# Transformer encoder with three attention kinds and gated feed-forward in float32

A Trainium2 kernel in raw Bass, and a series of changes to it. Each change is traced through the code, then its result is given.

Each engine runs its own instruction stream, and the streams meet only through counting semaphores, most of whose targets are computed from the layer `l` and the step. Weights come in as units of up to eight tiles into two `raw` slots; `act` rounds them to `w_hi`, the vector engine forms `w_lo`, and `times` multiplies the high and low parts into a PSUM `pair`. Attention runs as a loop of ticks over `jobs`: scores, bias and maximum, exponentials, turning the probabilities, multiplying by the values, and scaling, with each stage a fixed number of ticks behind the first. Many buffers share bytes at different times: the setup tables lie under `k_rows`, and `proj` lies under `ff_hi`. `pool` adds up the squares for the norms, issues the bias and cache DMAs, and masks the bias tables.

## The inputs

The reference program's inputs, by name, type and shape:

~~~text
x_prompt: float32 [1, 512, 1024]
x_sample: float32 [1, 64, 1024]
cache_a_k: float32 [2, 1, 128, 2, 64]
cache_a_v: float32 [2, 1, 128, 2, 64]
cache_b_k: float32 [2, 1, 256, 4, 128]
cache_b_v: float32 [2, 1, 256, 4, 128]
cache_c_k: float32 [2, 1, 256, 4, 64]
cache_c_v: float32 [2, 1, 256, 4, 64]
norm_attn: float32 [2, 1024]
w_in: float32 [2, 1024, 2816]
sinks_a: float32 [2, 4]
lam_q1: float32 [2, 64]
lam_k1: float32 [2, 64]
lam_q2: float32 [2, 64]
lam_k2: float32 [2, 64]
subln_b: float32 [2, 128]
rel_bias_c: float32 [2, 257, 4]
t5_table: float32 [32, 8]
w_out: float32 [2, 1024, 1024]
norm_ffn: float32 [2, 1024]
w_gate: float32 [2, 1024, 2816]
w_up: float32 [2, 1024, 2816]
w_down: float32 [2, 2816, 1024]
norm_final: float32 [1024]
~~~

## The kernel

This version passes the check below. Parts that the changes do not touch are left out, as marked.

~~~python
from contextlib import ExitStack
import concourse.bass as bass
from concourse import mybir
F32 = mybir.dt.float32
F32R = mybir.dt.float32r
ALU = mybir.AluOpType
ACT = mybir.ActivationFunctionType
AX_X = mybir.AxisListType.X
P = 128
CHUNK = 64
HD = 64
NEG_INF = -1e30
LAM_INIT = [0.2, 0.8 - 0.6 * 2.718281828459045 ** -0.3]
BACK = 384
WIDE = BACK + P
ROW = WIDE + P
UNIT = 8
class Job:
    def __init__(self, kind, head, block):
        self.kind, self.head, self.block = kind, head, block
        self.sample = block == 4
        self.rows = 64 if self.sample else P
# ... lines 23 to 35 left out
def encoder(nc, ins, outs, bias_rows_dram):
    DEPTH, D, _ = ins["w_in"].shape
    S = ins["x_prompt"].shape[1]
    TS = ins["x_sample"].shape[1]
    T = S + TS
    KD = D // P
    FF = ins["w_gate"].shape[2] // P
    NIN = ins["w_in"].shape[2] // P
    H2 = T // 2
    ST = S // P
    assert (S, TS, KD, NIN, FF) == (512, 64, 8, 22, 22)
    DOWN_SIZES = [8, 8, 6]
# ... lines 48 to 50 left out
    UNITS = DN0 + len(DOWN_SIZES) * KD
    SLOTS = 2
# ... lines 53 to 56 left out
    NJ = len(jobs)
# ... lines 58 to 62 left out
    NS = tiles
    for g, (_, js) in enumerate(groups):
        for j in js:
            j.group, j.last = g, j is js[-1]
    for what in (True, False):
        done = 0
        for j in jobs:
            if j.on_act == what:
                done += 2 if j.sample else 1
            if what:
                j.act_copies = done
            else:
                j.dve_copies = done
    ACT_COPIES, DVE_COPIES = jobs[-1].act_copies, jobs[-1].dve_copies
    NG = len(groups)
    TICKS = 7
    ctx = ExitStack()
    with ctx:
        used = []
        def sb_at(name, shape, offset, dt=F32):
            size = 4
            for n in shape[1:]:
                size *= n
            used.append(offset + size)
            return nc.alloc_sbuf_tensor_at(name, shape, dt, offset=BASE + offset)
        BASE = -(-nc.sbuf_base // 64) * 64
        TB = 4 * T
# ... lines 90 to 96 left out
        RS0 = MC0 + 4 * WIDE * 4
        AC0 = RS0 + TB
        SM0 = AC0 + 2 * TB
        x = sb_at("x", [P, KD, T], X0)
        ff_hi = sb_at("ff_hi", [P, FF, T], ACT0, F32R)
        ff_lo = sb_at("ff_lo", [P, FF, T], ACT0 + FF * TB, F32R)
        proj = sb_at("proj", [P, NIN, T], ACT0)
        mix_hi = sb_at("mix_hi", [P, KD, T], ACT0 + NIN * TB, F32R)
        mix_lo = sb_at("mix_lo", [P, KD, T], ACT0 + (NIN + KD) * TB, F32R)
        k_rows = sb_at("k_rows", [P, 5, 7 * P], ACT0 + NIN * TB)
        kcT = sb_at("kcT", [P, 13, P], ACT0 + (NIN + 2 * KD) * TB)
        vc = sb_at("vc", [P, 13 * P], ACT0 + (NIN + 2 * KD) * TB + 13 * P * 4)
        x_rows = sb_at("x_rows", [P, 5, D], ACT0)
        TAB0 = ACT0 + NIN * TB
        sel_t5 = sb_at("sel_t5", [32, ROW], TAB0)
        sel_c = sb_at("sel_c", [P, 2, ROW], TAB0 + ROW * 4)
        rows_t5 = sb_at("rows_t5", [8, ROW], TAB0 + 3 * ROW * 4)
        rows_c = sb_at("rows_c", [4 * DEPTH, ROW], TAB0 + 4 * ROW * 4)
        t5 = sb_at("t5", [32, 8], TAB0 + 5 * ROW * 4)
        rel = sb_at("rel", [P, 2, DEPTH, 4], TAB0 + 5 * ROW * 4 + 64)
        lam_in = sb_at("lam_in", [P, 4, DEPTH, HD], TAB0 + 5 * ROW * 4 + 256)
        lam_pr = sb_at("lam_pr", [P, DEPTH, 2, HD], TAB0 + 5 * ROW * 4 + 256 + 4 * DEPTH * HD * 4)
        gain_rows = sb_at("gain_rows", [(2 * DEPTH + 1) * KD + DEPTH, P],
                          TAB0 + 5 * ROW * 4 + 256 + 6 * DEPTH * HD * 4)
        xg_hi = sb_at("xg_hi", [P, KD, T], XG0, F32R)
        xg_lo = sb_at("xg_lo", [P, KD, T], XG0 + KD * TB, F32R)
        v_rows = sb_at("v_rows", [P, 5, 7 * P], XG0)
        p0 = XG0 + 5 * 7 * P * 4
        NPR, NPT = 6, 2
        probs = [sb_at(f"probs{i}", [P, WIDE], p0 + i * WIDE * 4) for i in range(NPR)]
        kc_rows = sb_at("kc_rows", [P, 13 * P], p0)
        probsT = [sb_at(f"probsT{i}", [P, 4, P], p0 + (NPR + i) * WIDE * 4) for i in range(NPT)]
        o_rows = [sb_at("o_rows0", [P, 5, P], p0 + (NPR + NPT) * WIDE * 4), sb_at("o_rows1", [P, 5, P], AC0)]
        y_rows = [sb_at(f"y_rows{i}", [P, D], XG0 + i * D * 4) for i in range(5)]
        raw = [sb_at(f"raw{i}", [P, UNIT, P], RING0 + i * UNIT * P * 4) for i in range(SLOTS)]
# ... lines 132 to 143 left out
        def small(name, shape):
            t = sb_at(name, shape, place[0])
            place[0] = -(-used[-1] // 32) * 32
            return t
# ... lines 148 to 168 left out
        pair = [ctx.enter_context(nc.psum_tensor(f"pair{i}", [P, 2, 512], F32)) for i in range(4)]
        bank = [pair[i // 2][:, i % 2, :] for i in range(8)]
        def halves(t):
            return t.rearrange("p (a b) -> p a b", a=2)
        def sem(name):
            return ctx.enter_context(nc.semaphore(name))
# ... lines 175 to 245 left out
        NORMS = 2
        def units_of(w):
            return w.rearrange("l (k p) (u c) -> l u p k c", p=P, c=P)
# ... lines 249 to 255 left out
        def layers(eng, body):
            for l in range(DEPTH):
                body(l)
# ... lines 259 to 264 left out
            def load(j, g, src, n=UNIT):
                sp.wait_ge(w_lo_ready, g + 1)
                sp.dma_start(raw[j][:, 0:n, :], src).then_inc(raw_landed[j], 16)
# ... lines 268 to 287 left out
        LANDS = UNITS // 2 + 1
        def landed(eng, l, j, pos):
            eng.wait_ge(raw_landed[j], 16 * (LANDS * l + pos // 2 + 2))
        @block.gpsimd
        def _(pool):
# ... lines 293 to 306 left out
            def squares(norm, first_wait):
                if first_wait is not None:
                    pool.wait_ge(sq_total, first_wait)
                pool.memset(sq_sum[:], 0.0).then_inc(sq_zeroed, 1)
                pool.wait_ge(sq_zeroed, norm + 1)
                with pool.Fori(0, KD) as m:
                    pool.wait_ge(sq_ready, KD * norm + m + 1)
                    pool.wait_ge(sq_added, KD * norm + m + 1)
                    pool.tensor_tensor(sq_sum[:], sq_sum[:], sq[:], ALU.add).then_inc(sq_added, 1)
                pool.wait_ge(sq_added, KD * (norm + 1) + 1)
            pool.sem_inc(sq_added, 1)
            squares(0, None)
            pool.wait_ge(rows_ready, 4)
            pool.dma_start(bias_rows_dram[0:8], rows_t5[:].unsqueeze(1).broadcast_to([8, P, ROW]))\
                .then_inc(bias_stored, 16)
            pool.dma_start(bias_rows_dram[8:8 + 4 * DEPTH],
                           rows_c[:].unsqueeze(1).broadcast_to([4 * DEPTH, P, ROW])).then_inc(bias_stored, 16)
            flat = bias_rows_dram.rearrange("i p r -> i (p r)")
            skewed = flat[:, P - 1:P - 1 + P * (ROW - 1)].rearrange("i (p c) -> p i c", c=ROW - 1)
            pool.wait_ge(bias_stored, 32)
            pool.dma_start(bias_b[:], skewed[:, 4:8, 0:WIDE]).then_inc(bias_t5_landed, 16)
            pool.dma_start(bias_a[:], skewed[:, 0:4, BACK - P:WIDE]).then_inc(bias_t5_landed, 16)
            pool.wait_ge(bias_t5_landed, 32)
            pool.memset(bias_b[0:64, :, WIDE - 64:WIDE], 8 * NEG_INF).then_inc(bias_t5_ready, 1)
            pool.memset(bias_a[0:64, :, 2 * P - 64:2 * P], 8 * NEG_INF).then_inc(bias_t5_ready, 1)
            pool.memset(bias_a[64:P, :, 0:64], 8 * NEG_INF).then_inc(bias_t5_ready, 1)
            def layer(l):
                pool.wait_ge(unit_done, UNITS * l + SLOTS)
                pool.dma_start(vc[:, 0:P], ins["cache_a_v"][l, 0].rearrange("p h d -> p (h d)"))\
                    .then_inc(vc_landed, 16)
                pool.dma_start(vc[:, P:9 * P].rearrange("p (r c) -> p r c", r=2),
                               ins["cache_b_v"][l, 0].rearrange("(r p) h d -> p r (h d)", p=P)).then_inc(vc_landed, 16)
                pool.dma_start(vc[:, 9 * P:13 * P].rearrange("p (r c) -> p r c", r=2),
                               ins["cache_c_v"][l, 0].rearrange("(r p) h d -> p r (h d)", p=P)).then_inc(vc_landed, 16)
                if l:
                    pool.wait_ge(ff_lo_ready, FF * l)
                pool.dma_start(bias_c[:], skewed[:, 8 + 4 * l:12 + 4 * l, 0:WIDE]).then_inc(bias_c_landed, 16)
                pool.wait_ge(bias_c_landed, 16 * l + 16)
                pool.memset(bias_c[0:64, :, WIDE - 64:WIDE], 8 * NEG_INF).then_inc(bias_c_ready, 1)
                pool.wait_ge(unit_done, UNITS * l + OUT0 + SLOTS)
                pool.dma_start(kc_rows[:, P:9 * P].rearrange("p (r c) -> p r c", r=2),
                               ins["cache_b_k"][l, 0].rearrange("(r p) h d -> p r (h d)", p=P)).then_inc(kc_landed, 16)
                pool.dma_start(kc_rows[:, 9 * P:13 * P].rearrange("p (r c) -> p r c", r=2),
                               ins["cache_c_k"][l, 0].rearrange("(r p) h d -> p r (h d)", p=P)).then_inc(kc_landed, 16)
                pool.dma_start(kc_rows[:, 0:P], ins["cache_a_k"][l, 0].rearrange("p h d -> p (h d)"))\
                    .then_inc(kc_landed, 16)
                for rows, ready, which in ((k_rows, k_rows_ready, "k"), (v_rows, v_rows_ready, "v")):
                    pool.wait_ge(ready, 14 * (l + 1))
                    def put(dst, src):
                        pool.dma_start(dst, src).then_inc(kv_stored, 16)
# ... lines 357 to 383 left out
        def copy_out(copy, j, done):
            full = sum(w == P for _, _, w in j.keys)
            src = bank[3 + j.n % 2].rearrange("p (t c) -> p t c", c=P)
            dst = probsT[j.n % NPT]
            copy(dst[:, 0:full, 0:j.rows], src[:, 0:full, 0:j.rows]).then_inc(done, 1)
            if j.sample:
                copy(dst[0:64, full, 0:j.rows], src[0:64, full, 0:j.rows]).then_inc(done, 1)
        def wait_probs_copied(eng, l, j):
            if j.on_act:
                eng.wait_ge(copied_act, ACT_COPIES * l + j.act_copies)
            else:
                eng.wait_ge(copied_dve, DVE_COPIES * l + j.dve_copies)
        @block.scalar
        def _(act):
            act.dma_start(t5[:], ins["t5_table"]).then_inc(tables_landed, 16)
            act.dma_start(sel_t5[:], ins["sel_t5"]).then_inc(tables_landed, 16)
            act.dma_start(sel_c[:], ins["sel_c"].rearrange("a p r -> p a r")).then_inc(tables_landed, 16)
            for l in range(DEPTH):
                act.dma_start(rel[:, :, l, :], ins["rel_bias_c"][l, 1:2 * P + 1].rearrange("(a p) h -> p a h", p=P))\
# ... lines 403 to 406 left out
            for n, name in enumerate(("lam_q1", "lam_k1", "lam_q2", "lam_k2")):
                act.dma_start(lam_in[:, n].rearrange("p l d -> p (l d)"),
                              ins[name].rearrange("l d -> (l d)").unsqueeze(0).broadcast_to([P, DEPTH * HD]))\
                    .then_inc(tables_landed, 16)
            act.wait_ge(gains_turned, 1)
            nc.scalar.activation(gains[:], bank[7][:, 0:(2 * DEPTH + 1) * KD + DEPTH], ACT.Copy)\
                .then_inc(gains_ready, 1)
            def split_hi(l, j, pos, n=UNIT):
                landed(act, l, j, pos)
                act.wait_ge(unit_done, UNITS * l + pos + j + 1)
                nc.scalar.activation(w_hi[j][:, 0:n, :], raw[j][:, 0:n, :], ACT.Copy).then_inc(w_hi_ready, 1)
            def feed(norm, m):
                act.wait_ge(x_ready, KD * norm + m + 1)
                nc.scalar.activation(xg_hi[:, m, :], x[:, m, :], ACT.Copy,
                                     scale=gains[:, norm * KD + m:norm * KD + m + 1]).then_inc(x_hi_ready, 1)
                act.wait_ge(sq_added, KD * norm + m + 1)
                nc.scalar.activation(sq[:], x[:, m, :], ACT.Square).then_inc(sq_ready, 1)
            def root(norm, src):
                act.wait_ge(sq_total, norm + 1)
                nc.scalar.activation(halves(rstd[:]), src, ACT.Sqrt, bias=eps6[:, 0:1], scale=1.0 / D)\
                    .then_inc(rms_ready, 1)
            act.wait_ge(gains_ready, 1)
            act.wait_ge(consts_ready, 5)
            for m in range(KD):
                feed(0, m)
            act.wait_ge(rows5_done, 2)
            nc.scalar.activation(rows_t5[:, 0:512], bank[4][0:8, :], ACT.Copy, scale=8.0).then_inc(rows_ready, 1)
            nc.scalar.activation(rows_t5[:, 512:ROW], bank[5][0:8, 0:ROW - 512], ACT.Copy, scale=8.0)\
                .then_inc(rows_ready, 1)
            act.wait_ge(rowsc_done, 2)
            nc.scalar.activation(rows_c[:, 0:512], bank[6][0:4 * DEPTH, :], ACT.Copy, scale=8.0)\
                .then_inc(rows_ready, 1)
            nc.scalar.activation(rows_c[:, 512:ROW], bank[7][0:4 * DEPTH, 0:ROW - 512], ACT.Copy, scale=8.0)\
                .then_inc(rows_ready, 1)
            act.wait_ge(lam_step, 4)
            nc.scalar.activation(lam_e[:], lam_s[:], ACT.Exp).then_inc(lam_exp, 1)
            def exps(l, j):
                act.wait_ge(shift_ready, NJ * l + j.n + 1)
                for m in range(j.maps):
                    s = j.s0 + m
                    pr = probs[s % NPR]
                    nc.scalar.activation(pr[0:j.rows, 0:j.width], pr[0:j.rows, 0:j.width], ACT.Exp,
                                         bias=shift[0:j.rows, s:s + 1], scale=0.125,
                                         accum_out=total[0:j.rows, s:s + 1]).then_inc(exp_done, 1)
                if j.kind == "A":
                    a = j.n - (NJ - 20)
                    nc.scalar.activation(sink_e[0:j.rows, a:a + 1], sinks8[0:j.rows, l, j.head:j.head + 1], ACT.Exp,
                                         bias=shift[0:j.rows, s:s + 1], scale=0.125).then_inc(sink_done, 1)
            def copy_probs(l, j):
                if not j.on_act:
                    return
                act.wait_ge(turned, NJ * l + j.n + 1)
                copy_out(nc.scalar.copy, j, copied_act)
            def o_squares(l, j):
                if j.kind != "B":
                    return
                act.wait_ge(o_ready, NJ * l + j.n + 1)
                o = o_rows[j.group % 2][0:j.rows, j.block, :]
                c = 5 * j.head + j.block
                nc.scalar.activation(bank[5 + j.n % 2][0:j.rows, 0:P], o, ACT.Square,
                                     accum_out=o_sq[0:j.rows, c:c + 1]).then_inc(o_sq_ready, 1)
            def mix_hi_out(l, g, part):
                act.wait_ge(mix_turned, 2 * (NG * l + g) + part + 1)
                m = groups[g][0]
                a, b = (0, S) if part == 0 else (S, T)
                if g == 0 and part == 0:
                    act.wait_ge(kv_stored, 16 * (12 * l + 12))
                nc.scalar.activation(mix_hi[:, m, a:b], bank[7][:, 0:b - a], ACT.Copy,
                                     scale=mix_scale[:, l, m:m + 1]).then_inc(mix_hi_ready, 1)
            def layer(l):
                split_hi(l, 0, IN0)
                split_hi(l, 1, IN0)
                root(NORMS * l, pair[2][:, :, 0:H2])
                with act.Fori(1, NIN // 2) as i:
                    for j in range(2):
                        split_hi(l, j, IN0 + 2 * i)
                split_hi(l, 0, OUT0)
                act.wait_ge(bias_stored, 32)
                for n in range(7):
                    act.wait_ge(rows_turned, 14 * l + 2 * n + 2)
                    src = pair[2 + n % 2]
                    nc.scalar.copy(k_rows[:, 0:ST, n * P:(n + 1) * P], src[:, 0, :].rearrange("p (t c) -> p t c", c=P))\
                        .then_inc(k_rows_ready, 1)
                    nc.scalar.copy(k_rows[0:TS, ST, n * P:(n + 1) * P], src[0:TS, 1, 0:P]).then_inc(k_rows_ready, 1)
                for n in range(4):
                    act.wait_ge(kc_turned, 4 * l + n + 1)
                    k = min(4, 13 - 4 * n)
                    nc.scalar.copy(kcT[:, 4 * n:4 * n + k, :],
                                   bank[4 + n][:, 0:k * P].rearrange("p (t c) -> p t c", c=P)).then_inc(kcT_ready, 1)
                for i in range(NJ + TICKS):
                    if i < NJ:
                        exps(l, jobs[i])
                    if 0 <= i - 2 < NJ:
                        copy_probs(l, jobs[i - 2])
                    if 0 <= i - 4 < NJ:
                        o_squares(l, jobs[i - 4])
                    if 0 <= i - 6 < NJ and jobs[i - 6].last:
                        mix_hi_out(l, jobs[i - 6].group, 0)
                        mix_hi_out(l, jobs[i - 6].group, 1)
                def out_step(i, j):
                    if j == 0:
                        split_hi(l, 1, OUT0 + 2 * i)
                    else:
                        split_hi(l, 0, OUT0 + 2 * i + 2)
                    feed(NORMS * l + 1, 2 * i + j)
                for m in range(KD):
                    out_step(m // 2, m % 2)
                def gu_step(f, i, last=False):
                    split_hi(l, 1, GU0 + 2 * f)
                    if f is first_f:
                        root(NORMS * l + 1, pair[2][:, :, 0:H2])
                    split_hi(l, 0, GU0 + 2 * f + 2)
                    act.wait_ge(gate_ready, FF * l + f + 1)
                    nc.scalar.activation(gate[i][:], gate[i][:], ACT.Silu).then_inc(silu_ready, 1)
                    act.wait_ge(prod_ready, FF * l + f + 1)
                    nc.scalar.activation(ff_hi[:, f, :], gate[i][:], ACT.Copy).then_inc(ff_hi_ready, 1)
                first_f = 0
# ... lines 524 to 526 left out
                with act.Fori(1, FF // 2) as i:
                    gu_step(2 * i, 0)
                    gu_step(2 * i + 1, 1)
                def down_step(i, last):
                    for n in range(6):
                        if not (last and n == 5):
                            split_hi(l, (n + 1) % 2, DN0 + 6 * i + (n + 1) // 2 * 2, DOWN_SIZES[(n + 1) % 3])
                        if n % 3 == 2:
                            feed(NORMS * l + 2, 2 * i + n // 3)
# ... lines 536 to 550 left out
        def _(dve):
# ... lines 552 to 554 left out
                nc.vector.tensor_copy(x[:, k, 0:S], pair[k % 2][:, 0, :])
                nc.vector.tensor_copy(x[:, k, S:T], pair[k % 2][:, 1, 0:TS]).then_inc(x_ready, 1)
            def split_lo(l, j, pos, n=UNIT):
                dve.wait_ge(w_hi_ready, UNITS * l + pos + j + 1)
                nc.vector.tensor_tensor(w_lo[j][:, 0:n, :], raw[j][:, 0:n, :], w_hi[j][:, 0:n, :].bitcast(F32),
                                        ALU.subtract).then_inc(w_lo_ready, 1)
            def feed(norm, m):
                dve.wait_ge(x_hi_ready, KD * norm + m + 1)
                nc.vector.scalar_tensor_tensor(out=xg_lo[:, m, :], in0=x[:, m, :],
                                               scalar=gains[:, norm * KD + m:norm * KD + m + 1],
                                               in1=xg_hi[:, m, :].bitcast(F32), op0=ALU.mult, op1=ALU.subtract)\
                    .then_inc(x_lo_ready, 1)
            def inverse_root(norm):
                dve.wait_ge(rms_ready, norm + 1)
                nc.vector.reciprocal(rstd[:], rstd[:]).then_inc(rstd_ready, 1)
                dve.wait_ge(rstd_ready, norm + 1)
            for m in range(KD):
                feed(0, m)
            dve.wait_ge(tables_landed, 16 * (8 + DEPTH))
            for l in range(DEPTH):
                for n in range(2):
                    nc.vector.tensor_tensor_reduce(lam_pr[:, l, n, :], lam_in[:, 2 * n, l, :],
                                                   lam_in[:, 2 * n + 1, l, :], 1.0, 0.0, ALU.mult, ALU.add,
                                                   lam_s[:, l, n:n + 1]).then_inc(lam_step, 1)
            nc.vector.tensor_scalar(sinks8[:], sinks[:], 8.0, None, ALU.mult).then_inc(lam_step, 1)
            dve.wait_ge(gains_ready, 1)
# ... lines 581 to 592 left out
            LAM_STEPS = 6 + 5 * DEPTH
            def proj_out(l, j, u):
                dve.wait_ge(unit_done, UNITS * l + IN0 + u + SLOTS + 1)
                nc.vector.tensor_tensor(halves(proj[:, u, :]), pair[j][:, :, 0:H2], halves(rstd[:]), ALU.mult)\
                    .then_inc(proj_ready, 1)
            def add_bias(l, j):
                for m in range(j.maps):
                    s = j.s0 + m
                    dve.wait_ge(scores_done, NS * l + s + 1)
                    if s == 0:
                        dve.wait_ge(kc_turned, 4 * l + 4)
                    if s >= NPR:
                        dve.wait_ge(turned, NJ * l + users[s - NPR] + 1)
                    bias = {"A": bias_a, "B": bias_b, "C": bias_c}[j.kind]
                    least = sinks8[0:j.rows, l, j.head:j.head + 1] if j.kind == "A" else -3e38
                    nc.vector.tensor_tensor_reduce(
                        probs[s % NPR][0:j.rows, 0:j.width], bank[s % 3][0:j.rows, 0:j.width],
                        bias[0:j.rows, j.head, j.bias0:j.bias0 + j.width], 1.0, least, ALU.add, ALU.max,
                        top[0:j.rows, s:s + 1]).then_inc(biased, 1)
                dve.wait_ge(biased, NS * l + j.s0 + j.maps)
                nc.vector.tensor_scalar(shift[0:j.rows, j.s0:j.s0 + j.maps], top[0:j.rows, j.s0:j.s0 + j.maps],
                                        -0.125, None, ALU.mult).then_inc(shift_ready, 1)
            def weigh(l, j):
                cols = slice(j.s0, j.s0 + j.maps)
                dve.wait_ge(exp_done, NS * l + j.s0 + j.maps)
                if j.kind == "A":
                    a = j.n - (NJ - 20)
                    dve.wait_ge(sink_done, 20 * l + a + 1)
                    nc.vector.tensor_tensor(total[0:j.rows, cols], total[0:j.rows, cols], sink_e[0:j.rows, a:a + 1],
                                            ALU.add).then_inc(sink_added, 1)
                    dve.wait_ge(sink_added, 20 * l + a + 1)
                nc.vector.reciprocal(inv[0:j.rows, cols], total[0:j.rows, cols]).then_inc(inv_ready, 1)
                if j.kind == "B":
                    dve.wait_ge(inv_ready, NJ * l + j.n + 1)
                    r = ratio[0:j.rows, j.n:j.n + 1]
                    nc.vector.scalar_tensor_tensor(out=r, in0=total[0:j.rows, j.s0:j.s0 + 1],
                                                   scalar=neg_lam[0:j.rows, l:l + 1],
                                                   in1=inv[0:j.rows, j.s0 + 1:j.s0 + 2],
                                                   op0=ALU.mult, op1=ALU.mult).then_inc(ratio_ready, 1)
                    dve.wait_ge(ratio_ready, 20 * l + j.n + 1)
                    p1 = probs[j.s0 % NPR][0:j.rows, 0:j.width]
                    p2 = probs[(j.s0 + 1) % NPR][0:j.rows, 0:j.width]
                    nc.vector.scalar_tensor_tensor(out=p1, in0=p2, scalar=r, in1=p1, op0=ALU.mult, op1=ALU.add)\
                        .then_inc(diff_ready, 1)
            def copy_probs(l, j):
                if j.on_act:
                    return
                dve.wait_ge(turned, NJ * l + j.n + 1)
                copy_out(nc.vector.tensor_copy, j, copied_dve)
            def o_out(l, j):
                dve.wait_ge(pv_done, NJ * l + j.n + 1)
                e, w = (0, P) if j.kind == "B" else (HD * (j.head % 2), HD)
                dve.wait_ge(inv_ready, NJ * l + j.n + 1)
                if j.group >= 2 and (j is groups[j.group][1][0]):
                    dve.wait_ge(mix_turned, 2 * (NG * l + j.group - 1))
                nc.vector.tensor_scalar(o_rows[j.group % 2][0:j.rows, j.block, e:e + w],
                                        bank[5 + j.n % 2][0:j.rows, 0:w], inv[0:j.rows, j.s0:j.s0 + 1], None,
                                        ALU.mult).then_inc(o_ready, 1)
            def o_norm(l, g):
                dve.wait_ge(o_rs_ready, 4 * l + g + 1)
                o = o_rows[g % 2]
                scale = o_rs[:, 5 * g:5 * g + 5].unsqueeze(2)
                nc.vector.tensor_tensor(o[:, 0:ST, :], o[:, 0:ST, :], scale[:, 0:ST].broadcast_to([P, ST, P]),
                                        ALU.mult)
                nc.vector.tensor_scalar(o[0:TS, ST, :], o[0:TS, ST, :], o_rs[0:TS, 5 * g + 4:5 * g + 5], None,
                                        ALU.mult).then_inc(o_normed, 1)
            def mix_lo_out(l, g, part):
                dve.wait_ge(mix_hi_ready, 2 * (NG * l + g) + part + 1)
                m = groups[g][0]
                a, b = (0, S) if part == 0 else (S, T)
                nc.vector.scalar_tensor_tensor(out=mix_lo[:, m, a:b], in0=bank[7][:, 0:b - a],
                                               scalar=mix_scale[:, l, m:m + 1], in1=mix_hi[:, m, a:b].bitcast(F32),
                                               op0=ALU.mult, op1=ALU.subtract).then_inc(mix_lo_ready, 1)
            def x_out(l, norm, m, j, unit):
                dve.wait_ge(unit_done, UNITS * l + unit + SLOTS + 1)
                nc.vector.tensor_tensor(halves(x[:, m, :]), pair[j][:, :, 0:H2], halves(x[:, m, :]), ALU.add)\
                    .then_inc(x_ready, 1)
                feed(norm, m)
            users = [j.n for j in jobs for _ in range(j.maps)]
            def layer(l):
# ... lines 673 to 676 left out
                def in_step(i):
                    split_lo(l, 0, IN0 + 2 * i)
                    proj_out(l, 1, 2 * i - 1)
                    split_lo(l, 1, IN0 + 2 * i)
                    proj_out(l, 0, 2 * i)
# ... lines 682 to 691 left out
                        .then_inc(v_rows_ready, 1)
                dve.wait_ge(bias_t5_ready, 3)
                dve.wait_ge(bias_c_ready, l + 1)
                dve.wait_ge(lam_step, LAM_STEPS)
                for i in range(NJ + TICKS):
                    if i < NJ:
                        add_bias(l, jobs[i])
                    if 0 <= i - 1 < NJ:
                        weigh(l, jobs[i - 1])
                    if 0 <= i - 2 < NJ:
                        copy_probs(l, jobs[i - 2])
                    if 0 <= i - 3 < NJ:
                        o_out(l, jobs[i - 3])
                    if 0 <= i - 5 < NJ and jobs[i - 5].last and jobs[i - 5].kind == "B":
                        o_norm(l, jobs[i - 5].group)
                    if 0 <= i - 6 < NJ and jobs[i - 6].last:
                        mix_lo_out(l, jobs[i - 6].group, 0)
                        mix_lo_out(l, jobs[i - 6].group, 1)
                dve.wait_ge(kv_stored, 16 * 12 * (l + 1))
                for i in range(KD // 2):
                    split_lo(l, 1, OUT0 + 2 * i)
                    x_out(l, NORMS * l + 1, 2 * i, 0, OUT0 + 2 * i)
                    split_lo(l, 0, OUT0 + 2 * i + 2)
                    x_out(l, NORMS * l + 1, 2 * i + 1, 1, OUT0 + 2 * i + 1)
                def gu_step(f, i, first=False):
                    split_lo(l, 1, GU0 + 2 * f)
                    if first:
# ... lines 719 to 724 left out
                    nc.vector.tensor_tensor(halves(up[:]), pair[2 * i + 1][:, :, 0:H2], halves(rstd[:]), ALU.mult)\
                        .then_inc(up_ready, 1)
                    dve.wait_ge(up_ready, FF * l + f + 1)
                    dve.wait_ge(silu_ready, FF * l + f + 1)
                    nc.vector.tensor_tensor(gate[i][:], gate[i][:], up[:], ALU.mult).then_inc(prod_ready, 1)
                    dve.wait_ge(ff_hi_ready, FF * l + f + 1)
                    nc.vector.tensor_tensor(ff_lo[:, f, :], gate[i][:], ff_hi[:, f, :].bitcast(F32), ALU.subtract)\
                        .then_inc(ff_lo_ready, 1)
                gu_step(0, 0, True)
                gu_step(1, 1)
                with dve.Fori(1, FF // 2) as i:
                    gu_step(2 * i, 0)
                    gu_step(2 * i + 1, 1)
                def down_step(i, last):
                    for n in range(6):
                        if not (last and n == 5):
                            split_lo(l, (n + 1) % 2, DN0 + 6 * i + (n + 1) // 2 * 2, DOWN_SIZES[(n + 1) % 3])
                        if n % 3 == 2:
                            x_out(l, NORMS * l + 2, 2 * i + n // 3, n // 3, DN0 + 6 * i + n)
# ... lines 744 to 752 left out
        def _(pe):
# ... lines 754 to 762 left out
            NGR = (2 * DEPTH + 1) * KD + DEPTH
# ... lines 764 to 775 left out
            pe.wait_ge(rows_ready, 4)
            def times(acc, j, k0, n, hi, lo, k_in, first, last, l=None, fresh=None):
                for k in range(n):
                    if fresh is not None:
                        pe.wait_ge(fresh[0], fresh[1] + k + 1)
                    for wt, xt in ((w_hi[j], hi), (w_hi[j], lo), (w_lo[j], hi)):
                        for h in range(2):
                            mm = nc.tensor.matmul(
                                acc[:, h, 0:H2], wt[:, k, :], xt[:, k_in + k, h * H2:(h + 1) * H2],
                                start=first and k == 0 and wt is w_hi[j] and xt is hi,
                                stop=last and k == n - 1 and wt is w_lo[j])
                mm.then_inc(unit_done, 1)
            def unit_ready(l, pos):
                pe.wait_ge(w_lo_ready, UNITS * l + pos + SLOTS + 1)
            def norm_sums(norm):
                pe.wait_ge(sq_added, KD * norm + KD + 1)
                pe.wait_ge(consts_ready, 5)
                for h in range(2):
                    mm = nc.tensor.matmul(pair[2][:, h, 0:H2], ones[:], sq_sum[:, h * H2:(h + 1) * H2],
                                          start=True, stop=True)
                mm.then_inc(sq_total, 1)
            def q_of(j, m):
                if j.kind == "A":
                    return j.head % 2, HD * (j.head // 2)
                if j.kind == "B":
                    return 4 + j.head, HD * m
                return 16 + j.head // 2, HD * (j.head % 2)
            K_TILE = {"A": lambda j: 2, "B": lambda j: 8 + j.head, "C": lambda j: 18 + j.head // 2}
            KC_TILE = {"A": lambda j, r: 12, "B": lambda j, r: 2 * j.head + r, "C": lambda j, r: 8 + 2 * (j.head // 2) + r}
            def scores(l, j):
                for m in range(j.maps):
                    s = j.s0 + m
                    if s >= 3:
                        pe.wait_ge(biased, NS * l + s - 2)
                    u, lo = q_of(j, m)
                    q = proj[lo:lo + HD, u, j.q0:j.q0 + j.rows]
                    out = bank[s % 3]
                    kt = K_TILE[j.kind](j)
                    if j.sample:
                        n = sum(c for c, _, _ in j.keys)
                        c0 = KC_TILE[j.kind](j, 0)
                        nc.tensor.matmul(out[0:j.rows, 0:n * P], q, kcT[lo:lo + HD, c0:c0 + n, :],
                                         start=True, stop=True, skip_group_check=True)
                        mm = nc.tensor.matmul(out[0:j.rows, n * P:n * P + TS], q, proj[lo:lo + HD, kt, S:T],
                                              start=True, stop=True, skip_group_check=True)
                    else:
                        k0 = j.keys[0][1] * P
                        mm = nc.tensor.matmul(out[:, 0:j.width], q, proj[lo:lo + HD, kt, k0:k0 + j.width],
                                              start=True, stop=True)
                    mm.then_inc(scores_done, 1)
            def turn(l, j):
                if j.kind == "B":
                    pe.wait_ge(diff_ready, 20 * l + j.n + 1)
                else:
                    pe.wait_ge(exp_done, NS * l + j.s0 + j.maps)
                if j.n >= 2:
                    wait_probs_copied(pe, l, jobs[j.n - 2])
                pr = probs[j.s0 % NPR]
                for n, (_, _, w) in enumerate(j.keys):
                    mm = nc.tensor.transpose(bank[3 + j.n % 2][0:w, n * P:n * P + j.rows],
                                             pr[0:j.rows, n * P:n * P + w], ident[0:j.rows, 0:j.rows])
                mm.then_inc(turned, 1)
            def values(l, j):
                wait_probs_copied(pe, l, j)
                if j.n >= 2:
                    pe.wait_ge(o_ready, NJ * l + j.n - 1)
                    if jobs[j.n - 2].kind == "B":
                        pe.wait_ge(o_sq_ready, 20 * l + j.n - 1)
                w = P if j.kind == "B" else HD
                c_new = {"A": HD * (j.head // 2), "B": P + P * j.head, "C": 5 * P + HD * j.head}[j.kind]
                for n, (cached, t, kw) in enumerate(j.keys):
                    if cached:
                        c = {"A": HD * (j.head // 2), "B": P + 4 * P * t + P * j.head,
                             "C": 9 * P + 2 * P * t + HD * j.head}[j.kind]
                        v = vc[:, c:c + w]
                    else:
                        v = v_rows[0:kw, t, c_new:c_new + w]
                    mm = nc.tensor.matmul(bank[5 + j.n % 2][0:j.rows, 0:w], probsT[j.n % NPT][0:kw, n, 0:j.rows], v,
                                          start=n == 0, stop=n == len(j.keys) - 1)
                mm.then_inc(pv_done, 1)
            def mix_turn(l, g):
                if groups[g][1][0].kind == "B":
                    pe.wait_ge(o_normed, 4 * l + g + 1)
                else:
                    pe.wait_ge(o_ready, NJ * l + groups[g][1][-1].n + 1)
                o = o_rows[g % 2]
                if g > 0:
                    pe.wait_ge(mix_lo_ready, 2 * (NG * l + g))
                for t in range(ST):
                    mm = nc.tensor.transpose(bank[7][:, t * P:(t + 1) * P], o[:, t, :], ident[:])
                mm.then_inc(mix_turned, 1)
                pe.wait_ge(mix_lo_ready, 2 * (NG * l + g) + 1)
                nc.tensor.transpose(bank[7][:, 0:TS], o[0:TS, ST, :], ident[0:TS, 0:TS]).then_inc(mix_turned, 1)
            def layer(l):
# ... lines 870 to 875 left out
                with pe.Fori(1, NIN // 2) as i:
                    for j in range(2):
                        unit_ready(l, IN0 + 2 * i + j)
                        pe.wait_ge(proj_ready, NIN * l + 2 * i + j - 1)
                        times(pair[j], j, 0, KD, xg_hi, xg_lo, 0, True, True)
                for n in range(7):
                    for which, tile in (("v", ([3] + [12, 13, 14, 15] + [20, 21])[n]),
                                        ("k", ([2] + [8, 9, 10, 11] + [18, 19])[n])):
                        dst = pair[(0 if which == "v" else 2) + n % 2]
                        if n == 0:
                            pe.wait_ge(proj_ready, NIN * (l + 1))
                        if n >= 2:
                            pe.wait_ge(v_rows_ready if which == "v" else k_rows_ready, 14 * l + 2 * (n - 1))
# ... lines 889 to 899 left out
                    mm.then_inc(kc_turned, 1)
                pe.wait_ge(kcT_ready, 4 * (l + 1))
                pe.wait_ge(v_rows_ready, 14 * (l + 1))
                pe.wait_ge(vc_landed, 48 * (l + 1))
                for i in range(NJ + TICKS):
                    if i < NJ:
                        scores(l, jobs[i])
                    if 0 <= i - 2 < NJ:
                        turn(l, jobs[i - 2])
                    if 0 <= i - 3 < NJ:
                        values(l, jobs[i - 3])
                    if 0 <= i - 6 < NJ and jobs[i - 6].last:
                        mix_turn(l, jobs[i - 6].group)
                pe.wait_ge(mix_lo_ready, 2 * NG * (l + 1))
                for j in range(2):
                    unit_ready(l, OUT0 + j)
                    times(pair[j], j, 0, KD, mix_hi, mix_lo, 0, True, True)
                with pe.Fori(1, KD // 2) as i:
                    for j in range(2):
                        unit_ready(l, OUT0 + 2 * i + j)
                        pe.wait_ge(x_ready, KD * (NORMS * l + 1) + 2 * i + j - 1)
                        times(pair[j], j, 0, KD, mix_hi, mix_lo, 0, True, True)
                def gu_step(f, i, first):
                    for j in range(2):
# ... lines 924 to 930 left out
                        if first is None:
                            pe.wait_ge(up_ready if j else gate_ready, FF * l + f - 1)
                        times(pair[2 * i + j], j, 0, KD, xg_hi, xg_lo, 0, True, True,
                              fresh=(x_lo_ready, KD * (NORMS * l + 1)) if first == 0 and j == 0 else None)
# ... lines 935 to 941 left out
                def down_step(i, first):
                    for n in range(6):
                        unit_ready(l, DN0 + 6 * i + n)
                        if n % 3 == 0:
                            if first:
                                pe.wait_ge(ff_lo_ready, FF * (l + 1))
                            else:
                                pe.wait_ge(x_ready, KD * (NORMS * l + 2) + 2 * i + n // 3 - 1)
                        times(pair[n // 3], n % 2, 0, DOWN_SIZES[n % 3], ff_hi, ff_lo, UNIT * (n % 3),
                              n % 3 == 0, n % 3 == 2)
# ... lines 952 to 966 left out
INPUTS = ["x_prompt", "x_sample", "cache_a_k", "cache_a_v", "cache_b_k", "cache_b_v", "cache_c_k", "cache_c_v",
          "norm_attn", "w_in", "sinks_a", "lam_q1", "lam_k1", "lam_q2", "lam_k2", "subln_b", "rel_bias_c",
          "t5_table", "w_out", "norm_ffn", "w_gate", "w_up", "w_down", "norm_final"]
OUTPUTS = {
# ... lines 971 to 978 left out
def position_constants():
    import numpy as np
    rel = np.arange(ROW - 1) - (BACK + P - 1)
    n = np.abs(rel)
    large = 8 + sum((n * n >= 64 * 2 ** e).astype(int) for e in range(1, 8))
    bucket = np.where(rel > 0, 16, 0) + np.where(n < 8, n, large)
    sel_t5 = np.zeros((32, ROW), np.float32)
    sel_t5[bucket, np.arange(ROW - 1)] = 1
    entry = np.clip(-rel, -128, 128) + 128 - 1
    sel_c = np.zeros((256, ROW), np.float32)
    sel_c[entry, np.arange(ROW - 1)] = 1
    return {"sel_t5": sel_t5, "sel_c": sel_c.reshape(2, 128, ROW), "identity": np.eye(P, dtype=np.float32)}
def kernel(**inputs):
# ... lines 992 to 996 left out
    for name, a in [(n, inputs[n]) for n in INPUTS] + list(position_constants().items()):
        a = np.ascontiguousarray(a)
        arrays[f"in_{name}"] = a
        ins[name] = nc.dram_tensor(f"in_{name}", a.shape, mybir.dt.from_np(a.dtype), kind="ExternalInput").ap()
    for name, shape in OUTPUTS.items():
        outs[name] = nc.dram_tensor(f"out_{name}", shape, F32, kind="ExternalOutput").ap()
    bias_rows = nc.dram_tensor("bias_rows", (16, P, ROW), F32, kind="Internal").ap()
# ... lines 1004 to 1007 left out
~~~

## The check

Each version is built for the chip and then run in the instruction-level simulator with its race detector on. The run must end, and the outputs must be finite and agree with the reference within bounds. A version can fail by a data race (a PSUM bank conflict among them), a semaphore race, a deadlock, NaN or inf, wrong values, a read of memory that it has not written, or a refusal by the build. The simulator fills memory that was never written with NaN and refuses most reads of bytes that still belong to an earlier tile.

## Change 1, to the kernel above

~~~diff
--- before.py
+++ after.py
@@ -418,7 +418,7 @@
             def feed(norm, m):
                 act.wait_ge(x_ready, KD * norm + m + 1)
                 nc.scalar.activation(xg_hi[:, m, :], x[:, m, :], ACT.Copy,
-                                     scale=gains[:, norm * KD + m:norm * KD + m + 1]).then_inc(x_hi_ready, 1)
+                                     scale=gains[:, bass.ds(norm * KD + m, 1)]).then_inc(x_hi_ready, 1)
                 act.wait_ge(sq_added, KD * norm + m + 1)
                 nc.scalar.activation(sq[:], x[:, m, :], ACT.Square).then_inc(sq_ready, 1)
             def root(norm, src):
@@ -427,7 +427,7 @@
                     .then_inc(rms_ready, 1)
             act.wait_ge(gains_ready, 1)
             act.wait_ge(consts_ready, 5)
-            for m in range(KD):
+            with act.Fori(0, KD) as m:
                 feed(0, m)
             act.wait_ge(rows5_done, 2)
             nc.scalar.activation(rows_t5[:, 0:512], bank[4][0:8, :], ACT.Copy, scale=8.0).then_inc(rows_ready, 1)
~~~

The first eight `feed(0, m)` calls on `act` now run in an `act.Fori` loop instead of a Python loop, and `feed` takes its `gains` column with `bass.ds`. Two things are to be checked: whether the loop index selects the same `gains`, `x` and `xg_hi` slices as before in every pass, and whether the `x_ready` and `sq_added` waits reach the right count in each pass.

In the first eight calls `norm` is 0, so `norm * KD + m` is `m`, and `bass.ds(norm * KD + m, 1)` is one column starting at `m`, as `m:m + 1` was. `act.Fori(0, KD)` runs `m` from 0 to 7, and `x[:, m, :]` and `xg_hi[:, m, :]` take that same index. Calls outside the loop, such as `feed(NORMS * l + 1, 2 * i + j)`, keep the same start and a length of one. Every slice is unchanged.

The copy into `x[:, k, S:T]` raises `x_ready` once per tile, so the target `m + 1` admits pass `m` when tiles 0 to `m` are in. `pool.sem_inc(sq_added, 1)` sets `sq_added` to 1, and each `tensor_tensor` in `squares` adds one. The targets run from 1 at `m` = 0 to 8 at `m` = 7, so pass `m` overwrites `sq` only after `m` additions have read it. Addition `m` needs `sq_ready` at `m + 1`, which pass `m` itself raises, so the two loops alternate without a circle. `act.wait_ge(gains_ready, 1)` still stands before the loop.

Verdict: it passes the check.

Result: the version passed the check.

## Change 2, to the kernel above

~~~diff
--- before.py
+++ after.py
@@ -107,17 +107,16 @@
         kcT = sb_at("kcT", [P, 13, P], ACT0 + (NIN + 2 * KD) * TB)
         vc = sb_at("vc", [P, 13 * P], ACT0 + (NIN + 2 * KD) * TB + 13 * P * 4)
         x_rows = sb_at("x_rows", [P, 5, D], ACT0)
-        TAB0 = ACT0 + NIN * TB
-        sel_t5 = sb_at("sel_t5", [32, ROW], TAB0)
-        sel_c = sb_at("sel_c", [P, 2, ROW], TAB0 + ROW * 4)
-        rows_t5 = sb_at("rows_t5", [8, ROW], TAB0 + 3 * ROW * 4)
-        rows_c = sb_at("rows_c", [4 * DEPTH, ROW], TAB0 + 4 * ROW * 4)
-        t5 = sb_at("t5", [32, 8], TAB0 + 5 * ROW * 4)
-        rel = sb_at("rel", [P, 2, DEPTH, 4], TAB0 + 5 * ROW * 4 + 64)
-        lam_in = sb_at("lam_in", [P, 4, DEPTH, HD], TAB0 + 5 * ROW * 4 + 256)
-        lam_pr = sb_at("lam_pr", [P, DEPTH, 2, HD], TAB0 + 5 * ROW * 4 + 256 + 4 * DEPTH * HD * 4)
+        sel_t5 = sb_at("sel_t5", [32, ROW], ACT0 + 5 * D * 4)
+        sel_c = sb_at("sel_c", [P, 2, ROW], ACT0 + 5 * D * 4 + ROW * 4)
+        rows_t5 = sb_at("rows_t5", [8, ROW], ACT0 + 5 * D * 4 + 3 * ROW * 4)
+        rows_c = sb_at("rows_c", [4 * DEPTH, ROW], ACT0 + 5 * D * 4 + 4 * ROW * 4)
+        t5 = sb_at("t5", [32, 8], ACT0 + 5 * D * 4 + 5 * ROW * 4)
+        rel = sb_at("rel", [P, 2, DEPTH, 4], ACT0 + 5 * D * 4 + 5 * ROW * 4 + 64)
+        lam_in = sb_at("lam_in", [P, 4, DEPTH, HD], ACT0 + 5 * D * 4 + 5 * ROW * 4 + 256)
+        lam_pr = sb_at("lam_pr", [P, DEPTH, 2, HD], ACT0 + 5 * D * 4 + 5 * ROW * 4 + 256 + 4 * DEPTH * HD * 4)
         gain_rows = sb_at("gain_rows", [(2 * DEPTH + 1) * KD + DEPTH, P],
-                          TAB0 + 5 * ROW * 4 + 256 + 6 * DEPTH * HD * 4)
+                          ACT0 + 5 * D * 4 + 5 * ROW * 4 + 256 + 6 * DEPTH * HD * 4)
         xg_hi = sb_at("xg_hi", [P, KD, T], XG0, F32R)
         xg_lo = sb_at("xg_lo", [P, KD, T], XG0 + KD * TB, F32R)
         v_rows = sb_at("v_rows", [P, 5, 7 * P], XG0)
@@ -481,7 +480,6 @@
                     for j in range(2):
                         split_hi(l, j, IN0 + 2 * i)
                 split_hi(l, 0, OUT0)
-                act.wait_ge(bias_stored, 32)
                 for n in range(7):
                     act.wait_ge(rows_turned, 14 * l + 2 * n + 2)
                     src = pair[2 + n % 2]
~~~

The setup tables move from the bytes under `k_rows` to those behind `x_rows`, inside `proj`, and the scalar engine's `bias_stored` wait before the `k_rows` copies is removed. Two things are to be checked: whether the moved tables share no bytes with `x_rows` or `k_rows`, and whether the DMAs reading `rows_t5` and `rows_c` finish before `proj_out` writes those bytes.

`D` is 1024, so `x_rows` fills bytes 0 to 20480 from `ACT0`. The tables follow; with two layers they take 16640 bytes and end at 37120. `k_rows` starts at `NIN * TB` = 22 * 2304 = 50688. The moved tables share no byte with either buffer.

They now lie in `proj`, whose tile `u` starts at 2304 * `u`. `rows_t5` covers 20480 + 7680 = 28160 to 30720, and `proj_out` for `u` = 12 writes 27648 to 29952, over its first part. `proj_out` waits only for `unit_done`. Behind that count, `pe.wait_ge(rows_ready, 4)` shows that `act` has written the rows; the same count lets `pool` issue the DMA that reads them. That DMA's end is told only by `bias_stored`, and the vector engine's `bias_t5_ready` wait, which would imply it, comes after the projections and the `v_rows` copies.

Nothing orders the read of `rows_t5` before the vector engine's write of `proj` tile 12. Tiles 13 and 14 meet `rows_c` in the same way, but they come later in `u`.

Verdict: it fails with a data race.

Result: the version failed with a data race.

~~~text
RaceCondition: Single-core race (core 0)
WRITE(proj_52) without proper synchronization with prior op READ(rows_t5_61) that updates bias_stored to 16, but this WRITE only waited on bias_stored >= 0. The prior op is SDMA packets on SWDGE queue 0 (qPoolDynamic) engines 0,1,2,3,4,5,6,7 (#6 on engine 0).
Prior Instruction I-457 :  PL DMACopy wait:S[rows_ready]>=4 out=[dt.float32@bias_rows_set:[[640, 1024], [1, 1], [1, 640]]] in=[dt.float32@rows_t5_61_set:[[640, 8], [0, 128], [1, 640]]] queue=qPoolDynamic mode=Copy oob_is_err=True cce_op=AluOpType.bypass single_packet=False ant_dge_precooked=False  update:S[bias_stored]+=16
[cut]
~~~

## Change 3, to the kernel above

~~~diff
--- before.py
+++ after.py
@@ -561,14 +561,14 @@
             def feed(norm, m):
                 dve.wait_ge(x_hi_ready, KD * norm + m + 1)
                 nc.vector.scalar_tensor_tensor(out=xg_lo[:, m, :], in0=x[:, m, :],
-                                               scalar=gains[:, norm * KD + m:norm * KD + m + 1],
+                                               scalar=gains[:, bass.ds(norm * KD + m, 1)],
                                                in1=xg_hi[:, m, :].bitcast(F32), op0=ALU.mult, op1=ALU.subtract)\
                     .then_inc(x_lo_ready, 1)
             def inverse_root(norm):
                 dve.wait_ge(rms_ready, norm + 1)
                 nc.vector.reciprocal(rstd[:], rstd[:]).then_inc(rstd_ready, 1)
                 dve.wait_ge(rstd_ready, norm + 1)
-            for m in range(KD):
+            with dve.Fori(0, KD) as m:
                 feed(0, m)
             dve.wait_ge(tables_landed, 16 * (8 + DEPTH))
             for l in range(DEPTH):
~~~

The first eight `feed(0, m)` calls on `dve` now run in a `dve.Fori` loop instead of a Python loop, and `feed` takes its `gains` scalar with `bass.ds`. Two things are to be checked: whether each pass addresses the intended `gains` column and `x`, `xg_hi` and `xg_lo` tiles, and whether the `x_hi_ready` wait covers the tiles read in that pass.

In these eight calls `norm` is 0, and `dve.Fori(0, KD)` gives `m` the values 0 to 7. `bass.ds(norm * KD + m, 1)` is the one column that `m:m + 1` named, and `x[:, m, :]`, `xg_hi[:, m, :]` and `xg_lo[:, m, :]` take the same index. `x_out` also calls `feed(norm, m)`, with the same start expression and a length of one, so its column does not move either.

`act` raises `x_hi_ready` once per tile, on the instruction that writes `xg_hi[:, m, :]`. The loop's target `KD * norm + m + 1` is `m + 1`, from 1 to 8, so pass `m` reads a tile that is written. Before writing it, `act` waited for `x_ready` at `m + 1`, which covers `x[:, m, :]`, and for `gains_ready`, which covers the scalar. That `act` step waits on `x_ready` and `sq_added` and never on `x_lo_ready`, so no circle arises. Each pass raises `x_lo_ready` once, eight in all, as the eight unrolled calls did.

Verdict: it passes the check.

Result: the version passed the check.
